# A change to a kernel

A Trainium2 kernel in raw Bass. Each change is traced through the code before it is run; then its result is given, and at the end why.

## The inputs

From the reference program:

~~~python
D_MODEL = 1024
BATCH = 1
SEQ = 512
DEPTH = 2
N_META = 16
CHUNK = 128
Q_BLOCK = 128
CONV_W = 256
CONV_K = 3
RET_HEADS = 4
RET_DK = 64
RET_DV = 64
MLA_HEADS = 8
MLA_NOPE = 64
MLA_ROPE = 32
MLA_V = 64
MLA_QK = MLA_NOPE + MLA_ROPE
Q_LORA = 256
KV_LORA = 128
MIX_OUT = CONV_W + RET_HEADS * RET_DV + MLA_HEADS * MLA_V
D_FF = 4 * D_MODEL
ROPE_BASE = 10000.0
NORM_EPS = 1e-6
IN_SIZES = (CONV_W, CONV_W, CONV_W,
            RET_HEADS * RET_DK, RET_HEADS * RET_DK, RET_HEADS * RET_DV, RET_HEADS * RET_DV,
            Q_LORA, KV_LORA, MLA_ROPE)
D_IN = sum(IN_SIZES)
kernel_name = "hymba_conv_retention_mla_hybrid"
_drawn_inputs = setup_inputs
def setup_inputs(seed: int = 0) -> dict:
    key = jax.random.key(seed)
    ks = jax.random.split(key, 16)
    nrm = jax.random.normal
    def gain(k, shape):
        return 1.0 + 0.02 * nrm(k, shape, jnp.float32)
    return {
        "x": nrm(ks[0], (BATCH, SEQ, D_MODEL), jnp.float32),
        "meta_tokens": nrm(ks[1], (N_META, D_MODEL), jnp.float32),
        "attn_norm_g": gain(ks[2], (DEPTH, D_MODEL)),
        "w_in": nrm(ks[3], (DEPTH, D_MODEL, D_IN), jnp.float32) * D_MODEL ** -0.5,
        "conv_w": nrm(ks[4], (DEPTH, CONV_K, CONV_W), jnp.float32) * CONV_K ** -0.5,
        "ret_gn_g": gain(ks[5], (DEPTH, RET_HEADS, RET_DV)),
        "q_norm_g": gain(ks[6], (DEPTH, Q_LORA)),
        "w_uq": nrm(ks[7], (DEPTH, Q_LORA, MLA_HEADS * MLA_QK), jnp.float32) * Q_LORA ** -0.5,
        "kv_norm_g": gain(ks[8], (DEPTH, KV_LORA)),
        "w_ukv": nrm(ks[9], (DEPTH, KV_LORA, MLA_HEADS * (MLA_NOPE + MLA_V)), jnp.float32) * KV_LORA ** -0.5,
        "q_head_norm_g": gain(ks[10], (DEPTH, MLA_QK)),
        "k_head_norm_g": gain(ks[11], (DEPTH, MLA_QK)),
        "w_out": nrm(ks[12], (DEPTH, MIX_OUT, D_MODEL), jnp.float32) * MIX_OUT ** -0.5,
        "mlp_norm_g": gain(ks[13], (DEPTH, D_MODEL)),
        "w_mlp_in": nrm(ks[14], (DEPTH, D_MODEL, D_FF), jnp.float32) * D_MODEL ** -0.5,
        "w_mlp_out": nrm(ks[15], (DEPTH, D_FF, D_MODEL), jnp.float32) * D_FF ** -0.5,
    }
def setup_inputs(seed=0):
    import zlib
    import numpy as np
    out = dict(_drawn_inputs(seed))
    spreads = {}
    factors = {'ret_gn_g': 7.842,
     'q_norm_g': 8.0,
     'kv_norm_g': 8.0,
     'q_head_norm_g': 8.0,
     'k_head_norm_g': 8.0}
    for name, (base, spread) in spreads.items():
        noise = np.random.default_rng([zlib.crc32(name.encode()), seed]).standard_normal(out[name].shape)
        drawn = base * np.exp(spread * noise) if base else spread * noise
        out[name] = __import__('jax').numpy.asarray(drawn.astype(out[name].dtype))
    for name, factor in factors.items():
        out[name] = (out[name] * factor).astype(out[name].dtype)
    return out
~~~

## The kernel

This version passes the check below. Parts that the changes do not touch are left out, as marked.

~~~python
from contextlib import ExitStack
import concourse.bass as bass
from concourse import mybir
F32 = mybir.dt.float32
F32R = mybir.dt.float32r
BF16 = mybir.dt.bfloat16
ALU = mybir.AluOpType
ACT = mybir.ActivationFunctionType
AX = mybir.AxisListType.X
P = 128
DEPTH, D, SEQ, META = 2, 1024, 512, 16
T = META + SEQ
TH = T // 2
KT = D // P
EPS = 1e-6
CONV_W = 256
RH, RD = 4, 64
NH, NOPE, ROPE, DV = 8, 64, 32, 64
QK = NOPE + ROPE
HG = NH // 2
Q_LORA, KV_LORA = 256, 128
DFF = 4 * D
FG = 1024
NGRP = DFF // FG
NT = 5
OFF_B, OFF_C, OFF_H = 0, 256, 512
OFF_RQ, OFF_RK, OFF_RV, OFF_RG = 768, 1024, 1280, 1536
OFF_CQ, OFF_CKV = 1792, 2048
D_IN = 2208
TA = [(0, META)] + [(META + P * i, P) for i in range(NT - 1)]
TB = [(P * i, min(P, T - P * i)) for i in range(NT)]
N_IN, N_OUT = 18, 8
PRE_TILES = N_IN + N_OUT
GT = 16
L_TILES = PRE_TILES + GT * NGRP
PRE_HALVES = 32
L_HALVES = PRE_HALVES + GT * NGRP
PRE_BLOCKS = PRE_HALVES // 2
L_BLOCKS = L_HALVES // 2
WS = 4
SS = 2
HALVES = ([("T", n) for n in range(6)] + [("U", 0), ("U", 1)] + [("T", n) for n in range(6, 10)] + [("U", 2), ("U", 3)]
          + [("T", 10), ("T", 11)] + [("U", 4), ("U", 5)] + [("T", n) for n in range(12, PRE_TILES)])
TILE_HALF = {n: i for i, (kind, n) in enumerate(HALVES) if kind == "T"}
MLA_HALF = {n: i for i, (kind, n) in enumerate(HALVES) if kind == "U"}
SLOT = {}
# ... lines 47 to 53 left out
LOADS = {0: [4], 1: [5], 2: [6], 3: [7], 4: [8], 5: [9], 6: [10], 7: [11, 12, 13], 8: [14], 9: [15, 16, 17],
         10: [18], 11: [19], 12: [20], 13: [21, 22, 23], 14: [24], 15: [25], 16: [26], 17: [27],
         18: [28], 19: [29], 20: [30], 21: [31]}
FREED = {4: ("T", 0), 5: ("T", 1), 6: ("T", 2), 7: ("T", 3), 8: ("T", 4), 9: ("T", 5), 10: ("T", 6), 11: ("T", 7),
# ... lines 58 to 60 left out
GAPS = {n: [] for n in range(6, 15)}
# ... lines 62 to 68 left out
AUX_SEQ = [x for g in range(6, 15) for x in GAPS[g]]
AUX_BANK = {x: 4 + i % 4 for i, x in enumerate(AUX_SEQ)}
AUX_PREV = {x: (AUX_SEQ[i - 4] if i >= 4 else None) for i, x in enumerate(AUX_SEQ)}
CONSTS = {}
# ... lines 73 to 78 left out
N_CONST = _c
PARAMS = {}
# ... lines 81 to 85 left out
N_PARAM = _c
NEG = -1e30
def trunk(nc, x, meta, consts, maskneg, params, w_in, w_uq, w_ukv, w_out, w_mlp_in, w_mlp_out, out):
    with ExitStack() as ctx:
        at = [nc.sbuf_base + (-nc.sbuf_base) % 32]
        def own(name, shape, dt=F32):
            size = 4 if dt != BF16 else 2
            for s in shape[1:]:
                size *= s
            off = at[0]
            at[0] += size + (-size) % 32
            return nc.alloc_sbuf_tensor_at(name, shape, dt, offset=off), off
        def over(name, shape, off, dt=F32):
            return nc.alloc_sbuf_tensor_at(name, shape, dt, offset=off)
        def sem(name):
            return ctx.enter_context(nc.semaphore(name))
# ... lines 102 to 112 left out
        V, _ = own("V", [P, NT, NH * DV])
# ... lines 114 to 143 left out
        def over_h(name, shape):
            size = 4
            for s in shape[1:]:
                size *= s
            t = over(name, shape, hoff[0])
            hoff[0] += size + (-size) % 32
            assert hoff[0] <= hreg + 2 * KT * TB4
            return t
        SC_OFF = [0, 528, 928, 1200, 1344]
        sc = over_h("sc", [P, 2, 1360])
# ... lines 154 to 166 left out
        ps = ctx.enter_context(nc.psum_tensor("ps", [P, 8, 512], F32))
        psf = ps[:, :, :].rearrange("p b c -> p (b c)")
        def C(name, rows=P):
            o, w = CONSTS[name]
            return con[0:rows, o:o + w]
        def PAR(name, i=0, rows=P):
            o, _ = PARAMS[name]
            return par[0:rows, o + i:o + i + 1]
        def pair(b):
            return ps[:, b:b + 2, 0:TH]
        def two(ap):
            return ap.rearrange("p (a b) -> p a b", a=2)
        def s_bank(u):
            return 4 + 2 * (u % 2)
        def o_bank(tt):
            return 3 - tt % 2
        def meta_keys(u):
            if u < NH:
                return ps[0:META, u % 2, 0:META]
            return ps[0:META, s_bank(u) + 1, META:META + P]
        ident = C("ident")
        lat_sq = [sq0, tmp, acc]
# ... lines 189 to 202 left out
        xm_new, xm_hi, xm_lo, xm_sq = sem("xm_new"), sem("xm_hi"), sem("xm_lo"), sem("xm_sq")
        ms_done = sem("ms_done")
        std_new = sem("std_new")
        s_new, s_hi, s_lo = sem("s_new"), sem("s_hi"), sem("s_lo")
        tabs_new = sem("tabs_new")
        raw_new, raw_sq, raw_ms = sem("raw_new"), sem("raw_sq"), sem("raw_ms")
        lat_std, lat_new, lat_hi, lat_lo = sem("lat_std"), sem("lat_new"), sem("lat_hi"), sem("lat_lo")
        kr_tr, kr_read, kr_ss = sem("kr_tr"), sem("kr_read"), sem("kr_ss")
        u_done, u_sq, u_ss, u_std, u_read, u_tok = (sem("u_done"), sem("u_sq"), sem("u_ss"), sem("u_std"),
                                                    sem("u_read"), sem("u_tok"))
        tr_done, tr_read = sem("tr_done"), sem("tr_read")
        rq_new, rp_done, rp_read = sem("rq_new"), sem("rp_done"), sem("rp_read")
        rv_tr, rv_read = sem("rv_tr"), sem("rv_read")
        gz_new, gate_new = sem("gz_new"), sem("gate_new")
        yc_new, yc_hi, yc_lo = sem("yc_new"), sem("yc_hi"), sem("yc_lo")
        rs_done, rs_read, rs_mask, ro_done, ro_read, ro_ss, ro_std, ro_tok, ry_tr, yr_new, yr_hi, yr_lo = (
            sem(n) for n in ("rs_done", "rs_read", "rs_mask", "ro_done", "ro_read", "ro_ss", "ro_std", "ro_tok",
                             "ry_tr", "yr_new", "yr_hi", "yr_lo"))
        a_s, a_max, a_exp, a_tr, a_pt, a_ptm, a_pv, a_o, a_ytr, ya_hi, ya_lo = (
            sem(n) for n in ("a_s", "a_max", "a_exp", "a_tr", "a_pt", "a_ptm", "a_pv", "a_o", "a_ytr",
                             "ya_hi", "ya_lo"))
        fin_tr, fin_read, out_done = sem("fin_tr"), sem("fin_read"), sem("out_done")
        def settle(eng):
            eng.sem_inc(settled, 1)
        def tile_no(l, n):
            return (l + 1) * L_TILES + n + 1
        def half_no(l, i):
            return l * L_HALVES + i + 1
        W_PRIME = 2
        def grp(l, g, n, per=GT):
            return l * 0 + (l * NGRP + g) * per + n + 1
        block = ctx.enter_context(nc.Block())
        @block.sync
        def _(sp):
            sp.dma_start(con[:, :], consts).then_inc(con_in, 16)
            sp.dma_start(mneg[:, :], maskneg).then_inc(con_in, 16)
            sp.dma_start(par[:, :], params[0]).then_inc(par_in, 16)
            sp.dma_start(xmeta[0:META, :], meta).then_inc(x_in, 16)
            sp.dma_start(xin[:, :, :], x[0].rearrange("(t p) d -> p t d", p=P)).then_inc(x_in, 16)
            def load(l, j, dst, src):
                sp.wait_ge(w_lo, W_PRIME + l * L_HALVES + 2 * (j - 1))
                settle(sp)
                sp.dma_start(dst, src).then_inc(stage_in[j % SS], 16)
            def slab(j, w=256):
                return stage[:, j % SS, 0:KT * w].rearrange("p (k n) -> p k n", k=KT)
            with sp.Fori(0, DEPTH) as l:
                def win(col, w=256):
                    return w_in[l, :, col:col + w].rearrange("(k p) n -> p k n", p=P)
                def uq(c):
                    return w_uq[l, :, c * HG * QK:(c + 1) * HG * QK].rearrange("(k p) n -> p k n", p=P)
# ... lines 253 to 266 left out
                def group(g):
                    for c in range(4):
                        sp.wait_ge(w_lo, W_PRIME + l * L_HALVES + PRE_HALVES + g * GT + 2 * (c - 1))
                        settle(sp)
                        sp.dma_start(slab(c), w_mlp_in[l, :, bass.ds(g * FG + c * 256, 256)]
                                     .rearrange("(k p) n -> p k n", p=P)).then_inc(stage_in[c % SS], 16)
                    for c in range(4):
                        sp.wait_ge(w_lo, W_PRIME + l * L_HALVES + PRE_HALVES + g * GT + 2 * (c + 3))
                        settle(sp)
                        sp.dma_start(slab(c), w_mlp_out[l, bass.ds(g * FG, FG), c * 256:(c + 1) * 256]
                                     .rearrange("(k p) n -> p k n", p=P)).then_inc(stage_in[c % SS], 16)
# ... lines 278 to 289 left out
        def _(pe):
# ... lines 291 to 302 left out
            def gemm(no, slot, rh, rl, ready, order=range(KT)):
                b = 2 * (no % 2)
                for k in order:
                    if ready:
                        ready(k)
                    for w, r in ((wh, rh), (wh, rl), (wl, rh)):
                        for c in range(2):
                            last = mm(ps[:, b + c, 0:TH], w[:, slot, k * P:(k + 1) * P],
                                      r[:, k, c * TH:(c + 1) * TH],
                                      start=(k == order[0] and w is wh and r is rh),
                                      stop=(k == order[-1] and w is wl))
                return last
            def tile(l, n, rh, rl, ready=None, order=range(KT)):
                pe.wait_ge(w_lo, W_PRIME + half_no(l, TILE_HALF[n]))
                pe.wait_ge(t_read, tile_no(l, n - 2))
                gemm(n, SLOT[TILE_HALF[n]], rh, rl, ready, order).then_inc(t_done, 1)
            def mean_square(first_bank):
                for c in range(2):
                    last = mm(ps[:, first_bank + c, 0:TH], C("ones"), acc[:, c * TH:(c + 1) * TH],
                              start=True, stop=True)
                last.then_inc(ms_done, 1)
# ... lines 324 to 328 left out
                        def ready(k):
                            if kind == "first" and m == 0:
                                pe.wait_ge(xm_lo, l * KT + k + 1)
# ... lines 332 to 336 left out
                        def ready(k):
                            if m == 8:
                                pe.wait_ge(s_lo, (l * NGRP + g) * 8 + k + 1)
                        gemm(m, m % WS, yh, yl, ready).then_inc(t_done, 1)
            with pe.Fori(0, DEPTH) as l:
                def aux_free(item):
                    prev = AUX_PREV[item]
                    if prev is not None:
                        kind, i = prev
                        pe.wait_ge(u_read if kind == "u" else tr_read, l * 20 + i + 1)
# ... lines 347 to 371 left out
                def unit_transpose(u):
                    b = AUX_BANK[("tr", u)]
                    aux_free(("tr", u))
                    R = TA[u % NT][1]
                    pe.wait_ge(u_tok, l * 20 + u + 1)
                    settle(pe)
                    for h in range(HG):
                        last = nc.tensor.transpose(ps[0:QK, b, h * P:h * P + R],
                                                   qn[0:R, u % 3, h * QK:(h + 1) * QK], ident[0:R, 0:R])
                    last.then_inc(tr_done, 1)
                def gap(n):
                    for kind, i in GAPS.get(n, []):
                        (unit if kind == "u" else unit_transpose)(i)
                def swap_halves(i):
                    b = 4 + 2 * (i % 2)
                    pe.wait_ge(rq_new, l * 4 + i + 1)
                    if i >= 2:
                        pe.wait_ge(rp_read, l * 4 + i - 1)
                    for c in range(2):
                        last = mm(ps[:, b + c, 0:TH], C("perm"), rqk[:, i, c * TH:(c + 1) * TH],
                                  start=True, stop=True)
                    last.then_inc(rp_done, 1)
                for n in range(N_IN):
                    def ready(k):
                        if n == 0:
                            pe.wait_ge(xa_lo, l * KT + k + 1)
# ... lines 398 to 401 left out
                    if n == 4:
                        for i, ks in ((0, (0, 1)), (1, (2,))):
# ... lines 404 to 406 left out
                            for k in ks:
                                pe.wait_ge(raw_sq, l * 3 + k + 1)
                                for c in range(2):
                                    last = mm(ps[:, b + c, 0:TH], C("ones"),
                                              lat_sq[k][:, c * TH:(c + 1) * TH],
                                              start=(k == ks[0]), stop=(k == ks[-1]))
                            last.then_inc(raw_ms, 1)
                    if n == 5:
                        pe.wait_ge(lat_std, l * 2 + 1)
                        pe.wait_ge(raw_new, l * 4 + 4)
                        settle(pe)
                        for tt, (t0, R) in enumerate(TA):
                            last = nc.tensor.transpose(ps[0:R, 6, tt * ROPE:(tt + 1) * ROPE],
                                                       krT[96:P, t0:t0 + R], ident[96:P, 96:P])
                        last.then_inc(kr_tr, 1)
                    if n == 6:
# ... lines 423 to 432 left out
                    if n == 16:
                        pe.wait_ge(gz_new, l * 4 + 2)
                        pe.wait_ge(rp_read, l * 4 + 4)
                        for it, (t0, R) in enumerate(TB):
                            for f in range(2):
                                o = (it % 2) * 256 + f * P
                                last = nc.tensor.transpose(ps[0:R, 4 + it // 2, o:o + P],
                                                           raw[:, f, t0:t0 + R], ident)
                        last.then_inc(rv_tr, 1)
                def ret_scores(h):
                    f, r = h // 2, RD * (h % 2)
                    kk, qq = rqk[r:r + RD, 2 + f, :], rqk[r:r + RD, f, :]
                    if h == 0:
                        pe.wait_ge(rv_read, l + 1)
                        pe.wait_ge(rp_read, l * 4 + 4)
                    if h >= 1:
                        pe.wait_ge(rs_read, l * 16 + 4 * (h - 1) + 1)
                    for c in range(2):
                        last = mm(ps[:, 4 + c, 0:TH], kk[:, 0:P], qq[:, c * TH:(c + 1) * TH], start=True, stop=True)
                    last.then_inc(rs_done, 1)
                    if h >= 1:
                        pe.wait_ge(rs_read, l * 16 + 4 * (h - 1) + 2)
                    mm(ps[:, 6, 0:T - P], kk[:, P:2 * P], qq[:, P:T], start=True, stop=True).then_inc(rs_done, 1)
                    if h >= 1:
                        pe.wait_ge(rs_read, l * 16 + 4 * (h - 1) + 4)
                    o = 0
                    for j in (2, 3, 4):
                        j0, R = TB[j]
                        last = mm(ps[0:R, 7, o:o + T - j0], kk[:, j0:j0 + R], qq[:, j0:T], start=True, stop=True)
                        o += T - j0
                    last.then_inc(rs_done, 1)
                def ret_sum(h):
                    pe.wait_ge(rs_mask, l * 4 + h + 1)
                    if h == 0:
                        pe.wait_ge(t_read, tile_no(l, N_IN - 1))
                    for it, (i0, R) in enumerate(TB):
                        for jt in range(it + 1):
                            j0, K = TB[jt]
                            o = SC_OFF[jt] + i0 - j0
                            b, o2 = 2 * (h // 2) + it // 4, (it % 4) * P + (h % 2) * RD
                            last = mm(ps[0:R, b, o2:o2 + RD],
                                      sc[0:K, h % 2, o:o + R], vtok[0:K, jt, h * RD:(h + 1) * RD],
                                      start=(jt == 0), stop=(jt == it))
                    last.then_inc(ro_done, 1)
                ret_scores(0)
                ret_scores(1)
                ret_sum(0)
                ret_scores(2)
                ret_sum(1)
                ret_scores(3)
                ret_sum(2)
                def scores(u):
                    tt, h = u // NH, u % NH
                    q0, R = TA[tt]
                    L = q0 + R
                    b = s_bank(u)
                    if u < 2:
                        pe.wait_ge(rs_read, l * 16 + 16)
                    else:
                        pe.wait_ge(a_exp, l * 40 + u - 1)
                    if u == 0:
                        pe.wait_ge(tr_read, l * 20 + 20)
                    n0 = min(L, 512)
                    q = qT[0:QK, h, q0:q0 + R]
                    pieces = [(0, n0)] + ([(512, L)] if L > 512 else [])
                    d0 = q0 if tt else 0
                    for i, (c0, c1) in enumerate(pieces):
                        if i:
                            pe.wait_ge(a_ptm, l * 40 + u - 1)
                        mm(psf[0:R, b * 512 + c0:b * 512 + c1], q, kT[0:QK, h, c0:c1], start=True, stop=False)
                        m0 = max(c0, d0)
                        last = mm(psf[0:R, b * 512 + m0:b * 512 + c1], identb[0:R, 0:R],
                                  maskb[0:R, m0 - d0:c1 - d0], start=False, stop=True)
                    last.then_inc(a_s, 1)
                def p_transpose(u):
                    tt, h = u // NH, u % NH
                    R = TA[tt][1]
                    pe.wait_ge(a_exp, l * 40 + u + 1)
                    if u == 0:
                        pe.wait_ge(ro_read, l * 4 + 2)
                    if u >= 2:
                        pe.wait_ge(a_ptm, l * 40 + u - 1)
                    if tt:
                        if u >= 10:
                            pe.wait_ge(a_pt, l * 32 + u - 10 + 1)
                        for b in range(1, tt + 1):
                            nc.tensor.transpose(ps[:, u % 2, (b - 1) * P:b * P],
                                                pb[:, u % 3, META + (b - 1) * P:META + b * P], ident)
                    settle(pe)
                    nc.tensor.transpose(meta_keys(u), pb[0:R, u % 3, 0:META],
                                        ident[0:R, 0:R]).then_inc(a_tr, 1)
                def p_v(u):
                    tt, h = u // NH, u % NH
                    R = TA[tt][1]
# ... lines 527 to 529 left out
                    if u == 0:
                        pe.wait_ge(ro_read, l * 4 + 4)
                    if h == 0 and tt >= 2:
                        pe.wait_ge(ya_lo, l * NT + tt - 1)
# ... lines 534 to 541 left out
                def y_transpose(tt):
                    R = TA[tt][1]
                    pe.wait_ge(a_o, l * NT + tt + 1)
                    settle(pe)
                    for f in range(4):
                        last = nc.tensor.transpose(ps[:, o_bank(tt), f * P:f * P + R], yo[0:R, f * P:(f + 1) * P],
                                                   ident[0:R, 0:R])
                    last.then_inc(a_ytr, 1)
# ... lines 550 to 561 left out
                def ret_transpose(f):
                    pe.wait_ge(ro_tok, l + 1)
                    settle(pe)
                    for it, (t0, R) in enumerate(TB):
                        last = nc.tensor.transpose(psf[:, (4 + 2 * f) * 512 + t0:(4 + 2 * f) * 512 + t0 + R],
                                                   ort[0:R, it, f * P:(f + 1) * P], ident[0:R, 0:R])
                    last.then_inc(ry_tr, 1)
                for n in range(N_IN, PRE_TILES):
                    def ready(k):
                        if n == N_IN:
                            if k < 2:
                                pe.wait_ge(yc_lo, l * 2 + k + 1)
                            elif k < 4:
                                pe.wait_ge(yr_lo, l * 2 + k - 1)
                            elif k == 4:
                                y_transpose(NT - 1)
                                ret_transpose(0)
                                ret_transpose(1)
                                pe.wait_ge(ya_lo, l * NT + NT)
# ... lines 581 to 587 left out
            for t in range(4):
                for f in range(2):
# ... lines 590 to 595 left out
                    last.then_inc(fin_tr, 1)
        def pt_read(eng, copy, l, u):
            tt = u // NH
            eng.wait_ge(a_tr, l * 40 + u + 1)
            if u - 3 >= NH:
                eng.wait_ge(a_pv, l * 40 + u - 2)
            src, dst = ps[:, u % 2, 0:tt * P], pt[:, u % 3, 0:tt * P]
            if u > NH:
                eng.wait_ge(a_pt, l * 32 + u - 8)
            if copy is None:
                nc.vector.tensor_copy(dst, src).then_inc(a_pt, 1)
            else:
                copy(dst, src, ACT.Copy).then_inc(a_pt, 1)
        def y_hi(act, A, l, tt):
            t0, R = TA[tt]
            act.wait_ge(a_ytr, l * NT + tt + 1)
            A(yh[:, 4:8, t0:t0 + R], ps[:, o_bank(tt), :].rearrange("p (f t) -> p f t", f=4)[:, :, 0:R],
              ACT.Copy).then_inc(ya_hi, 1)
        @block.scalar
        def _(act):
            A = nc.scalar.activation
            act.wait_ge(con_in, 32)
            act.wait_ge(par_in, 16)
            def x_split(g, k, sem_new, sem_hi, value):
                act.wait_ge(sem_new, value)
                A(hh[:, k, :], xT[:, k, :], ACT.Copy, scale=PAR(g, k)).then_inc(sem_hi, 1)
            for k in range(KT):
                x_split("attn_g", k, xa_new, xa_hi, k + 1)
            def source(i):
                st = stage[:, (i // 2) % SS, :]
                h = i % 2
                if HALVES[i] == ("T", 2):
                    return st[:, 0:KT * 160].rearrange("p (k n) -> p k n", k=KT)[:, :, 0:P], KT
                if HALVES[i] == ("T", 3):
                    return st[:, 0:KT * 160].rearrange("p (k n) -> p k n", k=KT)[:, :, 32:160], KT
                if HALVES[i][0] == "T":
                    return st.rearrange("p (k n) -> p k n", k=KT)[:, :, h * P:(h + 1) * P], KT
                w = HG * QK if HALVES[i][1] < 4 else 512
                return st[:, h * w:(h + 1) * w], w
            def hi(l, i):
# ... lines 636 to 641 left out
                else:
# ... lines 643 to 645 left out
                    else:
                        act.wait_ge(u_done, l * 20 + n + 1)
                A(dst, src, ACT.Copy).then_inc(w_hi, 1)
            def mlp_hi(l, g, m, freed):
                j = m // 2
                act.wait_ge(stage_in[j % SS], 16 * (l * (L_BLOCKS // 2) + PRE_BLOCKS // 2 + g * 4 + j // 2 + 1))
                act.wait_ge(t_done, freed)
                A(wh[:, m % WS, :].rearrange("p (k n) -> p k n", k=KT),
                  stage[:, j % SS, :].rearrange("p (k n) -> p k n", k=KT)[:, :, (m % 2) * P:(m % 2 + 1) * P],
                  ACT.Copy).then_inc(w_hi, 1)
            def root(value):
                act.wait_ge(ms_done, value)
                A(two(tmp[:, :]), pair(4), ACT.Sqrt, bias=C("eps"), scale=1.0 / D).then_inc(std_new, 1)
            def group(l, g, kind):
                for m in range(GT):
# ... lines 661 to 665 left out
                    if m < 8:
                        act.wait_ge(s_new, (l * NGRP + g) * 8 + m + 1)
                        A(yh[:, m, :], ts[:, m % 2, :], ACT.Copy).then_inc(s_hi, 1)
                    elif kind == "last":
                        if m == 8:
                            act.wait_ge(par_in, 16 * (l + 2))
                        x_split("attn_g", m - 8, xa_new, xa_hi, (l + 1) * KT + m - 7)
            with act.Fori(0, DEPTH) as l:
                def unit(u):
                    b = AUX_BANK[("u", u)]
                    c, tt = u // NT % 2, u % NT
                    R = TA[tt][1]
# ... lines 678 to 692 left out
                def unit_root(u):
                    tt = u % NT
                    R = TA[tt][1]
                    act.wait_ge(u_ss, l * 20 + u + 1)
                    if u < 10:
                        A(ust[0:R, u, :], uss[0:R, u % 3, :], ACT.Sqrt, bias=C("eps_q", R),
                          scale=1.0).then_inc(u_std, 1)
                    else:
                        A(ust[0:R, u, :], uss[0:R, u % 3, :], ACT.Sqrt, bias=small[0:R, 8 + tt:9 + tt],
                          scale=1.0 / QK).then_inc(u_std, 1)
                def unit_read(u):
                    b = AUX_BANK[("tr", u)]
                    c, tt = u // NT % 2, u % NT
                    t0, R = TA[tt]
                    act.wait_ge(tr_done, l * 20 + u + 1)
                    dst, g = (qT, "qh_g") if u < 10 else (kT, "kh_g")
                    A(dst[0:QK, c * HG:(c + 1) * HG, t0:t0 + R],
                      ps[0:QK, b, :].rearrange("p (h t) -> p h t", h=HG)[:, :, 0:R], ACT.Copy,
                      scale=PAR(g, 0, QK)).then_inc(tr_read, 1)
                def conv_hi(f):
                    act.wait_ge(yc_new, l * 2 + f + 1)
                    A(yh[:, f, :], btile[f][:, :], ACT.Copy).then_inc(yc_hi, 1)
                for i in range(4):
                    hi(l, i)
                for n in range(N_IN - 1):
# ... lines 718 to 725 left out
                    if n == 4:
                        for i in LOADS[n]:
                            hi(l, i)
                        for i, (b, s, d) in enumerate(((6, Q_LORA, tmp), (4, KV_LORA, sq0))):
                            act.wait_ge(raw_ms, l * 2 + 2)
                            A(two(d[:, :]), pair(b), ACT.Sqrt, bias=C("eps"), scale=1.0 / s).then_inc(lat_std, 1)
                        for k in range(3):
                            act.wait_ge(lat_new, l * 3 + k + 1)
                            A(ch[:, k, :], [raw[:, 0, :], raw[:, 1, :], ckv[:, :]][k], ACT.Copy).then_inc(lat_hi, 1)
                    items = GAPS.get(n, [])
                    for kind, i in items:
# ... lines 737 to 739 left out
                    for i in us[:2]:
                        unit(i)
                    for j, i in enumerate(us):
                        unit_root(i)
                        if j == 0 and len(us) == 3:
                            unit(us[2])
                    if n == 16:
                        conv_hi(0)
                    if n == 15:
                        for f in range(2):
                            act.wait_ge(gz_new, l * 4 + 3 + f)
                            A(gate[:, f, :], gate[:, f, :], ACT.Silu).then_inc(gate_new, 1)
                    if n != 4:
                        for i in LOADS[n]:
                            hi(l, i)
                for h in range(RH):
                    if h >= 2:
                        act.wait_ge(ro_done, l * 4 + h - 1)
                    act.wait_ge(rs_done, l * 12 + 3 * h + 1)
                    A(two(sc[:, h % 2, 0:T]), pair(4), ACT.Copy).then_inc(rs_read, 1)
                    act.wait_ge(rs_done, l * 12 + 3 * h + 2)
                    A(sc[:, h % 2, T:T + 400], ps[:, 6, 0:400], ACT.Copy).then_inc(rs_read, 1)
                    act.wait_ge(rs_done, l * 12 + 3 * h + 3)
                    A(sc[:, h % 2, 928:928 + 416], ps[:, 7, 0:416], ACT.Copy).then_inc(rs_read, 1)
                    A(sc[0:META, h % 2, 1344:1360], ps[0:META, 7, 416:432], ACT.Copy).then_inc(rs_read, 1)
                    if h == 0:
                        conv_hi(1)
                        for i in LOADS[N_IN - 1]:
                            hi(l, i)
                for u in range(40):
                    tt, h = u // NH, u % NH
                    q0, R = TA[tt]
                    L = q0 + R
                    b = s_bank(u)
                    act.wait_ge(a_max, l * 40 + u + 1)
                    if u >= 3:
                        act.wait_ge(a_tr, l * 40 + u - 2)
                    A(pb[0:R, u % 3, 0:L], psf[0:R, b * 512:b * 512 + L], ACT.Exp,
                      bias=nmax[0:R, u:u + 1], accum_out=esum[0:R, u:u + 1]).then_inc(a_exp, 1)
                    if u - 1 >= NH and (u - 1) % 2 == 1:
# ... lines 780 to 782 left out
                pt_read(act, A, l, 39)
                act.wait_ge(ro_ss, l + 1)
                A(small[:, 32:52], small[:, 52:72], ACT.Sqrt, bias=C("eps"), scale=1.0 / RD).then_inc(ro_std, 1)
                y_hi(act, A, l, NT - 1)
                for f in range(2):
                    act.wait_ge(yr_new, l * 2 + f + 1)
                    A(yh[:, 2 + f, :], gate[:, f, :], ACT.Copy).then_inc(yr_hi, 1)
                for n in range(N_IN, PRE_TILES):
                    x_split("mlp_g", n - N_IN, xm_new, xm_hi, l * KT + n - N_IN + 1)
# ... lines 792 to 800 left out
            for i in range(1, 8, 2):
                act.wait_ge(fin_tr, i + 1)
                t, f = i // 2, i % 2
                act.wait_ge(fin_read, i)
                A(xout[:, t, f * 512:(f + 1) * 512], ps[:, i % 4, :], ACT.Copy).then_inc(fin_read, 1)
        @block.vector
        def _(dve):
            TT = nc.vector.tensor_tensor
            TS = nc.vector.tensor_scalar
            STT = nc.vector.scalar_tensor_tensor
# ... lines 811 to 819 left out
            def x_low(g, k, sem_hi, sem_lo, value):
                dve.wait_ge(sem_hi, value)
                STT(hl[:, k, :], xT[:, k, :], PAR(g, k), hh[:, k, :].bitcast(F32), ALU.mult,
                    ALU.subtract).then_inc(sem_lo, 1)
            for k in range(KT):
                b = 2 * (k % 2)
                dve.wait_ge(xt_done, k + 1)
                copy(xT[:, k, 0:META], ps[:, b + 1, 0:META])
                copy(xT[:, k, META:T], ps[:, b, :]).then_inc(xt_read, 1)
                drain()
                dve.sem_inc(xa_new, 1)
# ... lines 831 to 833 left out
            def source(i):
                st = stage[:, (i // 2) % SS, :]
                h = i % 2
                if HALVES[i] == ("T", 2):
                    return st[:, 0:KT * 160].rearrange("p (k n) -> p k n", k=KT)[:, :, 0:P], KT
                if HALVES[i] == ("T", 3):
                    return st[:, 0:KT * 160].rearrange("p (k n) -> p k n", k=KT)[:, :, 32:160], KT
                if HALVES[i][0] == "T":
                    return st.rearrange("p (k n) -> p k n", k=KT)[:, :, h * P:(h + 1) * P], KT
                w = HG * QK if HALVES[i][1] < 4 else 512
                return st[:, h * w:(h + 1) * w], w
            def low(l, i):
                dve.wait_ge(w_hi, half_no(l, i))
                src, n = source(i)
                s = SLOT[i]
                if n == KT:
                    h, o = (w[:, s, :].rearrange("p (k n) -> p k n", k=KT) for w in (wh, wl))
                else:
                    h, o = (w[:, s, 0:n] for w in (wh, wl))
                TT(o, src, h.bitcast(F32), ALU.subtract).then_inc(w_lo, 1)
            def mlp_low(l, g, m):
                dve.wait_ge(w_hi, l * L_HALVES + PRE_HALVES + g * GT + m + 1)
                h, o = (w[:, m % WS, :].rearrange("p (k n) -> p k n", k=KT) for w in (wh, wl))
                src = stage[:, (m // 2) % SS, :].rearrange("p (k n) -> p k n", k=KT)
                TT(o, src[:, :, (m % 2) * P:(m % 2 + 1) * P], h.bitcast(F32), ALU.subtract).then_inc(w_lo, 1)
            def invert(value):
                dve.wait_ge(std_new, value)
                nc.vector.reciprocal(rstd[:, :], tmp[:, :])
                drain()
            def x_add(k, no, value, done):
                dve.wait_ge(t_done, value)
                TT(two(xT[:, k, :]), pair(2 * (no % 2)), two(xT[:, k, :]), ALU.add).then_inc(t_read, 1)
                drain()
                if done is not None:
                    dve.sem_inc(done, 1)
            def group(l, g, kind):
                for m in range(GT):
                    value = (l + 1) * L_TILES + PRE_TILES + g * GT + m + 1
                    if m < 8:
                        if kind == "first" and m == 0:
                            invert(2 * l + 2)
                        dve.wait_ge(t_done, value)
                        TT(two(tb[:, m % 2, :]), pair(2 * (m % 2)), two(rstd[:, :]), ALU.mult).then_inc(t_read, 1)
                        drain()
                        STT(ts[:, m % 2, :], tb[:, m % 2, :], 0.0, tb[:, m % 2, :], ALU.max,
# ... lines 879 to 890 left out
            with dve.Fori(0, DEPTH) as l:
                def unit_sum(u):
                    R = TA[u % NT][1]
                    w = QK if u < 10 else NOPE
                    dve.wait_ge(u_sq, l * 20 + u + 1)
                    if u >= 3:
                        dve.wait_ge(u_std, l * 20 + u - 2)
                    nc.vector.tensor_reduce(
                        uss[0:R, u % 3, :], [sq0, sq1][u % 2][0:R, 0:HG * w].rearrange("p (h d) -> p h d", h=HG),
                        AX, ALU.add).then_inc(u_ss, 1)
                def unit_norm(u):
                    b = AUX_BANK[("u", u)]
                    tt = u % NT
                    R = TA[tt][1]
# ... lines 905 to 911 left out
                    if u < 10:
# ... lines 913 to 915 left out
                        HR = ROPE // 2
                        tc, tsn = (rt[0:R, i, :].rearrange("p (h d) -> p h d", h=HG) for i in range(2))
                        def tab(i, a, c):
                            return tabs[0:R, i, tt, a:c].unsqueeze(1).broadcast_to([R, HG, c - a])
# ... lines 920 to 931 left out
                def scaled(n, dst, rows=slice(0, P)):
                    dve.wait_ge(t_done, tile_no(l, n))
                    b = 2 * (n % 2)
                    return TT(two(dst), ps[rows, b:b + 2, 0:TH], two(rstd[rows, :]), ALU.mult)
                def rope(i):
                    dve.wait_ge(rp_done, l * 4 + i + 1)
                    TT(two(tmp[:, :]), pair(4 + 2 * (i % 2)), two(C("rope_s")), ALU.mult)
                    TT(rqk[:, i, :], rqk[:, i, :], C("rope_c"), ALU.mult)
                    drain()
                    TT(rqk[:, i, :], rqk[:, i, :], tmp[:, :], ALU.add)
                    drain()
                    dve.sem_inc(rp_read, 1)
                def conv_out(f):
                    TT(btile[f][:, :], btile[f][:, :], cacc[f][:, :], ALU.mult).then_inc(yc_new, 1)
                def conv_low(f):
                    dve.wait_ge(yc_hi, l * 2 + f + 1)
                    TT(yl[:, f, :], btile[f][:, :], yh[:, f, :].bitcast(F32), ALU.subtract).then_inc(yc_lo, 1)
                def freed():
                    drain()
                    dve.sem_inc(t_read, 1)
                def rope_tables():
                    for i, (g, t) in enumerate((("qrope_g", "tok_c"), ("qrope_g", "tok_s"), ("krope_g", "tok_c"),
# ... lines 954 to 959 left out
                        else:
                            HR = ROPE // 2
# ... lines 962 to 969 left out
                for n in range(N_IN - 1):
# ... lines 971 to 1024 left out
                    if n == 5:
# ... lines 1026 to 1032 left out
                        HR = ROPE // 2
# ... lines 1034 to 1054 left out
                    if n == 16:
# ... lines 1056 to 1062 left out
                        drain()
                        dve.sem_inc(rv_read, 1)
                    if n == 16:
                        conv_out(0)
# ... lines 1067 to 1071 left out
                def heads(ap, r, a, b, pair_no):
                    return ap[0:r, a:b, :].rearrange("p t (h d) -> p t h d", h=RH)[:, :, 2 * pair_no:2 * pair_no + 2, :]
                squares = (pt, sc[:, 0, 0:1024].rearrange("p (a c) -> p a c", a=2))
                parts = ((P, 0, NT - 1), (TB[-1][1], NT - 1, NT))
                def ret_out(c):
                    dve.wait_ge(ro_done, l * 4 + 2 * c + 2)
                    o = CONSTS["g_out"][0]
                    decay = con[:, o:o + NT * RH].rearrange("p (t h) -> p t h", t=NT)
                    for i, (r, a, b) in enumerate(parts):
                        TT(heads(ort, r, a, b, c),
                           ps[0:r, 2 * c + i, 0:(b - a) * P].rearrange("p (t h d) -> p t h d", h=2, d=RD),
                           decay[0:r, a:b, 2 * c:2 * c + 2].unsqueeze(3).broadcast_to([r, b - a, 2, RD]),
                           ALU.mult).then_inc(ro_read, 1)
                    drain()
                def ret_squares(c):
                    for i, (r, a, b) in enumerate(parts):
                        sq = squares[c][0:r, i, 0:(b - a) * P].rearrange("p (t h d) -> p t h d", h=2, d=RD)
                        TT(sq, heads(ort, r, a, b, c), heads(ort, r, a, b, c), ALU.mult)
                    drain()
                    ss = small[:, 52:72].rearrange("p (t h) -> p t h", t=NT)
                    for i, (r, a, b) in enumerate(parts):
                        sq = squares[c][0:r, i, 0:(b - a) * P].rearrange("p (t h d) -> p t h d", h=2, d=RD)
                        nc.vector.tensor_reduce(ss[0:r, a:b, 2 * c:2 * c + 2], sq, AX, ALU.add)
                def ret_mask(h):
                    dve.wait_ge(rs_read, l * 16 + 4 * h + 4)
                    for j, (t0, R) in enumerate(TB):
                        o = SC_OFF[j]
                        TT(sc[0:R, h % 2, o:o + R], sc[0:R, h % 2, o:o + R], C("keep", R)[:, 0:R], ALU.mult)
                    drain()
                    dve.sem_inc(rs_mask, 1)
                scaled(N_IN - 1, btile[1][:, :])
                freed()
                conv_out(1)
                ret_mask(0)
                for i in LOADS[N_IN - 1]:
                    low(l, i)
                conv_low(1)
                ret_mask(1)
                ret_mask(2)
                ret_out(0)
                ret_squares(0)
                ret_mask(3)
                def biggest(u):
                    tt = u // NH
                    q0, R = TA[tt]
                    b = s_bank(u)
                    dve.wait_ge(a_s, l * 40 + u + 1)
                    nc.vector.tensor_reduce(nmax[0:R, u:u + 1], psf[0:R, b * 512:b * 512 + q0 + R], AX, ALU.max,
                                            negate=True).then_inc(a_max, 1)
                def ptm_read(u):
                    R = TA[u // NH][1]
                    dve.wait_ge(a_tr, l * 40 + u + 1)
                    if u >= 2:
                        dve.wait_ge(a_pv, l * 40 + u - 1)
                    copy(ptm[0:META, u % 2, 0:R], meta_keys(u)).then_inc(a_ptm, 1)
                def normalised(tt):
                    R = TA[tt][1]
                    dve.wait_ge(a_pv, l * 40 + tt * NH + NH)
                    nc.vector.reciprocal(esum[0:R, tt * NH:(tt + 1) * NH], esum[0:R, tt * NH:(tt + 1) * NH])
                    drain()
                    if tt:
                        dve.wait_ge(a_ytr, l * NT + tt)
                    TT(yo[0:R, :].rearrange("p (h d) -> p h d", h=NH),
                       ps[0:R, o_bank(tt), :].rearrange("p (h d) -> p h d", h=NH),
                       esum[0:R, tt * NH:(tt + 1) * NH].unsqueeze(2).broadcast_to([R, NH, DV]),
                       ALU.mult).then_inc(a_o, 1)
                def y_low(tt):
                    t0, R = TA[tt]
                    dve.wait_ge(ya_hi, l * NT + tt + 1)
                    TT(yl[:, 4:8, t0:t0 + R], ps[:, o_bank(tt), :].rearrange("p (f t) -> p f t", f=4)[:, :, 0:R],
                       yh[:, 4:8, t0:t0 + R].bitcast(F32), ALU.subtract).then_inc(ya_lo, 1)
                def ret_norm():
                    dve.wait_ge(ro_std, l + 1)
                    nc.vector.reciprocal(small[:, 32:52], small[:, 32:52])
                    drain()
                    scale = small[:, 32:52].rearrange("p (t h) -> p t h", t=NT)
                    for r, a, b in parts:
                        o = ort[0:r, a:b, :].rearrange("p t (h d) -> p t h d", h=RH)
                        TT(o, o, scale[0:r, a:b, :].unsqueeze(3).broadcast_to([r, b - a, RH, RD]), ALU.mult)
                    drain()
                    dve.sem_inc(ro_tok, 1)
                def ret_gate(f):
                    dve.wait_ge(gate_new, l * 2 + 2)
                    dve.wait_ge(ry_tr, l * 2 + f + 1)
                    o = (4 + 2 * f) * 512
                    STT(gate[:, f, :], psf[:, o:o + T], PAR("ret_g", f), gate[:, f, :], ALU.mult,
                        ALU.mult).then_inc(yr_new, 1)
                def ret_low(f):
                    dve.wait_ge(yr_hi, l * 2 + f + 1)
                    TT(yl[:, 2 + f, :], gate[:, f, :], yh[:, 2 + f, :].bitcast(F32), ALU.subtract).then_inc(yr_lo, 1)
                biggest(0)
                biggest(1)
# ... lines 1164 to 1202 left out
            for i in range(0, 8, 2):
                dve.wait_ge(fin_tr, i + 1)
                if i:
                    dve.wait_ge(fin_read, i)
                copy(xout[:, i // 2, 0:512], ps[:, i % 4, :]).then_inc(fin_read, 1)
        @block.gpsimd
        def _(pool):
# ... lines 1210 to 1231 left out
    def put(name, a):
        o, w = CONSTS[name]
        c[:, o:o + w] = a
# ... lines 1235 to 1239 left out
    def angles(dim):
        inv = f(1.0) / (f(10000.0) ** (np.arange(0, dim, 2, dtype=f) / f(dim)))
        ang = np.arange(T, dtype=f)[:, None] * inv[None, :]
        return np.cos(ang).astype(f), np.sin(ang).astype(f)
# ... lines 1244 to 1249 left out
    for t, (t0, n) in enumerate(TA):
# ... lines 1251 to 1262 left out
def kernel(x, meta_tokens, attn_norm_g, w_in, conv_w, ret_gn_g, q_norm_g, w_uq, kv_norm_g, w_ukv,
# ... lines 1264 to 1269 left out
    def put(name, a):
        o, w = PARAMS[name]
        par[:DEPTH, :a.shape[1], o:o + w] = a
# ... lines 1273 to 1287 left out
    args = [nc.dram_tensor(n, a.shape, mybir.dt.from_np(a.dtype), kind="ExternalInput").ap()
            for n, a in arrays.items()]
    out = nc.dram_tensor("out_dram", (1, SEQ, D), F32, kind="ExternalOutput").ap()
# ... lines 1291 to 1293 left out
~~~

## The check

Each version is built for the chip and then run in the instruction-level simulator with its race detector on. The run must end, and the outputs must be finite and agree with the reference within bounds. A version can fail by a data race, a semaphore race, a deadlock, NaN or inf, wrong values, a read of memory that it has not written, or a refusal by the build. The simulator fills memory that was never written with NaN and refuses most reads of bytes that still belong to an earlier tile.

## Change 1, to the kernel above

~~~diff
--- before.py
+++ after.py
@@ -215,8 +215,8 @@
         rv_tr, rv_read = sem("rv_tr"), sem("rv_read")
         gz_new, gate_new = sem("gz_new"), sem("gate_new")
         yc_new, yc_hi, yc_lo = sem("yc_new"), sem("yc_hi"), sem("yc_lo")
-        rs_done, rs_read, rs_mask, ro_done, ro_read, ro_ss, ro_std, ro_tok, ry_tr, yr_new, yr_hi, yr_lo = (
-            sem(n) for n in ("rs_done", "rs_read", "rs_mask", "ro_done", "ro_read", "ro_ss", "ro_std", "ro_tok",
+        rs_done, rs_read, rs_diag, ro_done, ro_read, ro_ss, ro_std, ro_tok, ry_tr, yr_new, yr_hi, yr_lo = (
+            sem(n) for n in ("rs_done", "rs_read", "rs_diag", "ro_done", "ro_read", "ro_ss", "ro_std", "ro_tok",
                              "ry_tr", "yr_new", "yr_hi", "yr_lo"))
         a_s, a_max, a_exp, a_tr, a_pt, a_ptm, a_pv, a_o, a_ytr, ya_hi, ya_lo = (
             sem(n) for n in ("a_s", "a_max", "a_exp", "a_tr", "a_pt", "a_ptm", "a_pv", "a_o", "a_ytr",
@@ -446,15 +446,18 @@
                         pe.wait_ge(rv_read, l + 1)
                         pe.wait_ge(rp_read, l * 4 + 4)
                     if h >= 1:
-                        pe.wait_ge(rs_read, l * 16 + 4 * (h - 1) + 1)
+                        pe.wait_ge(rs_read, l * 20 + 5 * (h - 1) + 2)
+                        pe.wait_ge(rs_diag, l * 20 + 5 * (h - 1) + 1)
                     for c in range(2):
                         last = mm(ps[:, 4 + c, 0:TH], kk[:, 0:P], qq[:, c * TH:(c + 1) * TH], start=True, stop=True)
                     last.then_inc(rs_done, 1)
                     if h >= 1:
-                        pe.wait_ge(rs_read, l * 16 + 4 * (h - 1) + 2)
+                        pe.wait_ge(rs_read, l * 20 + 5 * (h - 1) + 3)
+                        pe.wait_ge(rs_diag, l * 20 + 5 * (h - 1) + 2)
                     mm(ps[:, 6, 0:T - P], kk[:, P:2 * P], qq[:, P:T], start=True, stop=True).then_inc(rs_done, 1)
                     if h >= 1:
-                        pe.wait_ge(rs_read, l * 16 + 4 * (h - 1) + 4)
+                        pe.wait_ge(rs_read, l * 20 + 5 * h)
+                        pe.wait_ge(rs_diag, l * 20 + 5 * h)
                     o = 0
                     for j in (2, 3, 4):
                         j0, R = TB[j]
@@ -462,7 +465,8 @@
                         o += T - j0
                     last.then_inc(rs_done, 1)
                 def ret_sum(h):
-                    pe.wait_ge(rs_mask, l * 4 + h + 1)
+                    pe.wait_ge(rs_read, l * 20 + 5 * h + 5)
+                    pe.wait_ge(rs_diag, l * 20 + 5 * h + 5)
                     if h == 0:
                         pe.wait_ge(t_read, tile_no(l, N_IN - 1))
                     for it, (i0, R) in enumerate(TB):
@@ -487,7 +491,8 @@
                     L = q0 + R
                     b = s_bank(u)
                     if u < 2:
-                        pe.wait_ge(rs_read, l * 16 + 16)
+                        pe.wait_ge(rs_read, l * 20 + 20)
+                        pe.wait_ge(rs_diag, l * 20 + 20)
                     else:
                         pe.wait_ge(a_exp, l * 40 + u - 1)
                     if u == 0:
@@ -755,13 +760,17 @@
                 for h in range(RH):
                     if h >= 2:
                         act.wait_ge(ro_done, l * 4 + h - 1)
+                    s = sc[:, h % 2, :]
                     act.wait_ge(rs_done, l * 12 + 3 * h + 1)
-                    A(two(sc[:, h % 2, 0:T]), pair(4), ACT.Copy).then_inc(rs_read, 1)
+                    A(s[:, P:TH], ps[:, 4, P:TH], ACT.Copy).then_inc(rs_read, 1)
+                    A(s[:, TH:T], ps[:, 5, 0:TH], ACT.Copy).then_inc(rs_read, 1)
                     act.wait_ge(rs_done, l * 12 + 3 * h + 2)
-                    A(sc[:, h % 2, T:T + 400], ps[:, 6, 0:400], ACT.Copy).then_inc(rs_read, 1)
+                    A(s[:, SC_OFF[1] + P:SC_OFF[2]], ps[:, 6, P:T - P], ACT.Copy).then_inc(rs_read, 1)
                     act.wait_ge(rs_done, l * 12 + 3 * h + 3)
-                    A(sc[:, h % 2, 928:928 + 416], ps[:, 7, 0:416], ACT.Copy).then_inc(rs_read, 1)
-                    A(sc[0:META, h % 2, 1344:1360], ps[0:META, 7, 416:432], ACT.Copy).then_inc(rs_read, 1)
+                    for j in (2, 3):
+                        o = SC_OFF[j] - SC_OFF[2]
+                        A(s[:, SC_OFF[j] + P:SC_OFF[j + 1]], ps[:, 7, o + P:o + SC_OFF[j + 1] - SC_OFF[j]],
+                          ACT.Copy).then_inc(rs_read, 1)
                     if h == 0:
                         conv_hi(1)
                         for i in LOADS[N_IN - 1]:
@@ -1092,25 +1101,26 @@
                     for i, (r, a, b) in enumerate(parts):
                         sq = squares[c][0:r, i, 0:(b - a) * P].rearrange("p (t h d) -> p t h d", h=2, d=RD)
                         nc.vector.tensor_reduce(ss[0:r, a:b, 2 * c:2 * c + 2], sq, AX, ALU.add)
-                def ret_mask(h):
-                    dve.wait_ge(rs_read, l * 16 + 4 * h + 4)
+                def ret_diag(h):
+                    if h >= 2:
+                        dve.wait_ge(ro_done, l * 4 + h - 1)
                     for j, (t0, R) in enumerate(TB):
-                        o = SC_OFF[j]
-                        TT(sc[0:R, h % 2, o:o + R], sc[0:R, h % 2, o:o + R], C("keep", R)[:, 0:R], ALU.mult)
-                    drain()
-                    dve.sem_inc(rs_mask, 1)
+                        dve.wait_ge(rs_done, l * 12 + 3 * h + min(j, 2) + 1)
+                        b, c = (4, 0) if j == 0 else (6, 0) if j == 1 else (7, SC_OFF[j] - SC_OFF[2])
+                        TT(sc[0:R, h % 2, SC_OFF[j]:SC_OFF[j] + R], ps[0:R, b, c:c + R], C("keep", R)[:, 0:R],
+                           ALU.mult).then_inc(rs_diag, 1)
                 scaled(N_IN - 1, btile[1][:, :])
                 freed()
                 conv_out(1)
-                ret_mask(0)
+                ret_diag(0)
                 for i in LOADS[N_IN - 1]:
                     low(l, i)
                 conv_low(1)
-                ret_mask(1)
-                ret_mask(2)
+                ret_diag(1)
+                ret_diag(2)
                 ret_out(0)
                 ret_squares(0)
-                ret_mask(3)
+                ret_diag(3)
                 def biggest(u):
                     tt = u // NH
                     q0, R = TA[tt]
~~~

### Trace

1. The hunks, in order.
- Semaphores: `rs_mask` is replaced by `rs_diag`; the count of twelve names is unchanged.
- PE `ret_scores`: waits before banks 4/5, 6 and 7 now use `rs_read` at 20 per layer plus `rs_diag`.
- PE `ret_sum`: `rs_mask` becomes `rs_read` and `rs_diag` at `5 * h + 5`.
- PE `scores`, u < 2: waits for 20 of each.
- ACT head loop: five copies of off-diagonal pieces, PSUM 4, 5, 6, 7 to `sc`.
- DVE: `ret_mask`, in place on `sc`, becomes `ret_diag`, which reads PSUM 4, 6, 7 and writes the diagonal blocks. The calls keep their places.

2. Is every byte of `sc` that `ret_sum` reads still produced? T = 528, TH = 264, `SC_OFF = [0, 528, 928, 1200, 1344]`.
- Block 0: DVE writes 0:128 from bank 4 0:128; ACT writes 128:264 from bank 4 128:264 and 264:528 from bank 5 0:264.
- Block 1: DVE writes 528:656 from bank 6 0:128; ACT writes 656:928 from bank 6 128:400.
- Block 2: DVE writes 928:1056 from bank 7 0:128; ACT writes 1056:1200 from 128:272.
- Block 3: o = 1200 - 928 = 272. DVE writes 1200:1328 from 272:400; ACT writes 1328:1344 from 400:416.
- Block 4: DVE writes rows 0:16, 1344:1360 from 416:432.
The PE writes bank 7 at o = 0, 272, 416 with widths 272, 144, 16. Source and destination widths agree, the pieces tile 0:1360, and the two engines never write the same bytes. The values equal the old copy followed by the mask.

3. Do the counts fit? ACT increments `rs_read` 2 + 1 + 2 = 5 times per head and DVE increments `rs_diag` 5 times, so 20 each per layer.
- l = 0, h = 1: banks 4/5 wait for `rs_read` 2 and `rs_diag` 1, bank 6 for 3 and 2, bank 7 for 5 and 5. These are exactly the last readers of each bank for h = 0.
- l = 0, h = 2: 7 and 6, 8 and 7, 10 and 10.
- l = 1, h = 3: 32 and 31, 33 and 32, 35 and 35.
- `ret_sum(3)` in layer 1 waits for 40 and 40, the final total.
Each semaphore has one incrementing engine, and waits are on `>=`. The counts hold.

4. What went away with `ret_mask`? It waited for ACT's copies and ended in `drain()` and `dve.sem_inc(rs_mask, 1)`. The new increments hang on the multiplies themselves, so they fire at completion, and `ret_sum` waits for all five. The loss of the drain leaves no incomplete write in front of the PE. The removed `dve.wait_ge(rs_read, l * 16 + 4 * h + 4)` also put DVE behind ACT; step 8 returns to this.

5. Can slot reuse hurt? ACT keeps `act.wait_ge(ro_done, l * 4 + h - 1)` for h >= 2 and DVE gains the same wait. For h = 2 that is `ro_done` 1, after `ret_sum(0)` read slot 0; for h = 3 it is 2, after `ret_sum(1)`. For h = 0 `sc` lies in the region made by `over_h`; the first DVE write follows `rs_done`, issued by the PE after its n < 18 tiles, and matmuls complete in order as the Trainium skill's TensorE page states. `squares[1]` also uses slot 0; its DVE call is on left-out lines, but its inputs need `ro_done` 4, later than slot 0's last use by `ret_sum(2)`. No new overwrite appears.

6. Does any cycle form? PE order is scores 0, scores 1, sum 0, scores 2, sum 1, scores 3, sum 2.
- Scores 1 needs ACT head 0 and `ret_diag(0)`; both need only scores 0. DVE runs `conv_out(1)` before it, and ACT's `conv_hi(1)` follows its head 0 copies.
- Sum 0 needs `rs_diag` 5 and the `t_read` given by `freed()`, both earlier on DVE.
- Scores 2 needs `ret_diag(1)`, which needs scores 1. `ret_diag(2)` needs sum 0 and scores 2.
- Sum 1 then runs; scores 3 needs `ret_diag(2)`. DVE's `ret_out(0)` waits for `ro_done` 2, given by sum 1, before `ret_diag(3)`.
- `ret_diag(3)` needs sum 1 and scores 3. Both are available.
The order proceeds to the end in each layer.

7. Are the new operands legal? The multiply has one PSUM input and one SBUF input, `C("keep", R)[:, 0:R]`, with fp32 output in SBUF and partitions from 0. ACT reads fp32 PSUM pieces each inside one bank. Rows 0:16 for block 4 match the PE's `ps[0:R, 7, ...]`. Nothing unwritten is read.

8. Who may be in one PSUM bank at once? At head 0 of layer 0 the PE raises `rs_done` to 1. ACT then issues
`A(s[:, P:TH], ps[:, 4, P:TH], ACT.Copy)`,
and DVE, also after `rs_done` 1, issues the multiply with `ps[0:R, 4, 0:128]`. Both read bank 4 on partitions 0-127. Is there a wait from one to the other? In ACT's loop the copies wait only for `rs_done`, and for `ro_done` when h >= 2. `ret_diag` waits only for `rs_done` and the same `ro_done`. Neither waits on the other's `rs_read` or `rs_diag`; only the PE reads those. So the two reads have no order.

9. The same holds elsewhere. In bank 6 after `rs_done` 2, ACT reads 128:400 and DVE 0:128. In bank 7 after `rs_done` 3, ACT reads 128:272 and 400:416 while DVE reads 0:128, 272:400 and 416:432. For h = 2, both engines are released by the same `ro_done` 1 and `rs_done` 7. Bank 5 has ACT alone.

10. Do disjoint columns or read-only access close this? The Trainium skill's PSUM page says no: two different engines on one bank and 32-partition quadrant collide, ScalarE read with VectorE read included, whatever the columns, and readers mostly get wrong data along with the error. It asks for a semaphore guard per bank.

11. Do other printed accesses share a bank this way? `biggest` and the `ACT.Exp` read are ordered by `a_max`. `y_low` waits for `ya_hi`. For u >= NH, `meta_keys` goes to `s_bank(u) + 1`, away from bank `u % 2` read by `pt_read`. The final copies wait for each other through `fin_read`. The head loop before the change had ACT alone in banks 4 to 7. The new reads are therefore a kind of pairing that these printed places do not contain.

12. Weighing. Coverage, counts, slot reuse, order of progress and operands close. What remains is unordered ACT and DVE access to banks 4, 6 and 7, possible from the first head of the first layer and repeated for all four heads. The arithmetic itself would be right, so if the checker does not treat two reads of one bank as a conflict, the version would pass; that is the chief doubt. The forecast is a PSUM bank conflict, first at bank 4 between ACT's `ps[:, 4, P:TH]` read and the `ret_diag(0)` multiply.

Verdict before the run: it fails with a data race (chance of passing: 36 in 100).

### Result

The version failed with a data race.

~~~text
PsumBankConflict: PSUM bank conflict (core 0): DVE READ(ps) and the earlier Activation READ(ps) both use PSUM bank 4, partitions 0-31, and nothing orders them: the earlier instruction is Activation instruction #118 and engine DVE is only synchronized with Activation instructions through #117.
Prior Instruction I-6503 : ACT Activation wait:S[rs_done]>=R[Activation_tmp_6500] out=[dt.float32@sc_90_set+128:[[2720, 128], [1, 136]]] in=[dt.float32@ps_set+2176:[[4096, 128], [1, 136]], 0, 1, 0] func=ActivationFunctionType.Copy  update:S[rs_read]++1
Current Instruction I-8131 : DVE TensorTensor wait:S[rs_done]>=R[DVE_tmp_8128] out=[dt.float32@sc_90_set:[[2720, 128], [1, 128]]] in=[dt.float32@ps_set+2048:[[4096, 128], [1, 128]], dt.float32@con_60_set+384:[[1930, 128], [1, 128]]] op=AluOpType.mult  update:S[rs_diag]++1
~~~

## Trying a fix

Steps 8 and 9 found this: the DVE multiply into `sc` and ACT #118, the `ps[:, 4, P:TH]` copy, both read bank 4 behind `rs_done` alone. DVE must wait for ACT's last read of each shared bank: `rs_read` 1, 3 and 5 of the head for banks 4, 6 and 7.

~~~diff
--- before.py
+++ after.py
@@ -1107,4 +1107,5 @@
                     for j, (t0, R) in enumerate(TB):
                         dve.wait_ge(rs_done, l * 12 + 3 * h + min(j, 2) + 1)
+                        dve.wait_ge(rs_read, l * 20 + 5 * h + 2 * min(j, 2) + 1)
                         b, c = (4, 0) if j == 0 else (6, 0) if j == 1 else (7, SC_OFF[j] - SC_OFF[2])
                         TT(sc[0:R, h % 2, SC_OFF[j]:SC_OFF[j] + R], ps[0:R, b, c:c + R], C("keep", R)[:, 0:R],
~~~

ACT's copies of a head now precede DVE's read in banks 4, 6 and 7. The next head's ACT reads follow `rs_done`, which the PE gives only after waiting for `rs_diag`. No cycle appears: ACT's copies never wait for the same head's `rs_diag`, and the removed `ret_mask` already waited for all of them. Remaining risk: a left-out line that counts `rs_read` at 16 per layer, or a conflict hidden behind the first. Chance of passing: 88 in 100.

The patched version passed the check.

The run confirms that the unordered reads were the fault and that the recounted waits let both layers end; the patched version was not run on a chip. The patch cures it, giving up the overlap of ACT and DVE within banks 4, 6 and 7. "DVE must wait" is too strong: ACT could wait for DVE instead. The waits for banks 6 and 7 were not tested alone. The `rs_done` wait above the new line is now implied.

## Why change 1 failed

The deciding rule is in the Trainium skill's PSUM page: two engines on one bank and quadrant need an order, even for two reads of disjoint columns. Before the change ACT alone read banks 4 to 7 in this head loop, and `ret_mask` worked in `sc` after `rs_read`.

By that page, a chip would raise PSUM_COLLISION and mostly return wrong data to the readers whenever the reads overlap in time (not run).

The trace in hindsight. Step 8 decided it, and step 10 supplied the rule that disjoint columns and read-only access do not help. Step 3 holds: its counts stayed in use in the patched version, which passed. The result settles the doubt of step 12: the checker does treat two reads of one bank as a conflict. The further pairs of step 9 in banks 6 and 7 follow from the code, but no run reported them; the patched version orders them too, with ACT first in each bank. The use of `squares[1]` in step 5 rests on a call in left-out lines.

To carry over. When a change splits the evacuation of a PSUM bank between ScalarE and VectorE, look for a wait, or a chain of waits, that orders one reader after the other for each bank and quadrant that both touch; a shared wait on the producing matmul and disjoint columns do not order them.
